# A change to a kernel

A Trainium2 kernel in raw Bass. Each change is traced through the code before it is run; then its result is given, and at the end why.

## The inputs

From the reference program:

~~~python
D_MODEL = 1024
BATCH = 1
SEQ = 512
DEPTH = 1
N_HEADS = 8
QK_NOPE_DIM = 64
QK_ROPE_DIM = 32
V_HEAD_DIM = 64
Q_LORA_RANK = 256
KV_LORA_RANK = 128
ATTN_WIDTH = N_HEADS * V_HEAD_DIM
CONV_WIDTH = 512
CONV_K = 3
N_BRANCH = 2
BRANCH_WIDTH = 512
D_FF = 2816
N_SUB = 3
ROPE_THETA = 10000.0
Q_BLOCK = 128
EPS = 1e-6
IN_COLS = Q_LORA_RANK + KV_LORA_RANK + QK_ROPE_DIM + 3 * CONV_WIDTH + N_BRANCH * D_MODEL
DEPTH_2 = 2
GRID_W = 64
CTX_LEN = 256
EXPAND = 2
D_INNER = EXPAND * D_MODEL
HG_HEAD_DIM = 128
HG_HEADS = D_INNER // HG_HEAD_DIM
HG_STREAMS = 5
FT_GROUPS = 8
FT_GROUP_DIM = D_INNER // FT_GROUPS
CHUNK = 64
N_MIXERS = 2
N_HGRN = (DEPTH_2 + 1) // 2
N_FOURIER = DEPTH_2 // 2
_drawn_inputs = setup_inputs
def setup_inputs(seed=0):
    out = dict(first_inputs(seed))
    for name, value in second_inputs(seed + 1).items():
        if name != "x":
            out[name + "_2"] = value
    return out
def setup_inputs(seed=0):
    import zlib
    import numpy as np
    out = dict(_drawn_inputs(seed))
    spreads = {}
    factors = {'b_ada': 2.951,
     'q_a_norm': 8.0,
     'kv_a_norm': 8.0,
     'q_norm_nope': 8.0,
     'k_norm_nope': 8.0,
     'q_norm_rope': 8.0,
     'k_norm_rope': 8.0,
     'ctx_2': 8.0,
     'c_ctx_2': 8.0,
     'ada_b_2': 7.52,
     'norm_g_2': 4.502,
     'hg_lb_logits_2': 8.0,
     'hg_norm_g_2': 8.0}
    for name, (base, spread) in spreads.items():
        noise = np.random.default_rng([zlib.crc32(name.encode()), seed]).standard_normal(out[name].shape)
        drawn = base * np.exp(spread * noise) if base else spread * noise
        out[name] = __import__('jax').numpy.asarray(drawn.astype(out[name].dtype))
    for name, factor in factors.items():
        out[name] = (out[name] * factor).astype(out[name].dtype)
    return out
~~~

## The kernel

This version passes the check below. Parts that the changes do not touch are left out, as marked.

~~~python
from contextlib import ExitStack
import numpy as np
import concourse.bass as bass
from concourse import mybir
ALU = mybir.AluOpType
ACT = mybir.ActivationFunctionType
AX = mybir.AxisListType
F32 = mybir.dt.float32
F32R = mybir.dt.float32r
I32 = mybir.dt.int32
U8 = mybir.dt.uint8
P = 128
T, TC = 512, 256
D = 1024
KD = D // P
FF = 2816
KF = FF // P
W2S = 3
# ... lines 19 to 21 left out
HG = 16
# ... lines 23 to 25 left out
ATT_SCALE = float((DN + DR) ** -0.5)
NEG = -3.0e38
RING = 3
LEAD = 2
N_FFN = 2 * KF + KD * W2S
N_IN = 4
N_CONV = 12
N_UP = 3
N_GB = 3 * KD
N_OUT = KD
S_FFN1 = 0
S_MIX = S_FFN1 + N_FFN
S_FFN2 = S_MIX + N_IN + N_CONV + N_UP + N_GB + N_OUT
S_HG = S_FFN2 + N_FFN
S_FT = S_HG + 6 * HG
# ... lines 41 to 43 left out
N_VEC = 17
COLS = {}
# ... lines 46 to 54 left out
def build(nc, ws, ada, colsd, constd, maskd, dftcd, dftsd, xd, ctxd, posd, out):
    with ExitStack() as ctx:
        def sem(name):
            return ctx.enter_context(nc.semaphore(name))
        def sb(name, shape, dt=F32, where=ctx):
            return where.enter_context(nc.sbuf_tensor(name, shape, dt))
        raw = sb("raw", [P, RING, D])
# ... lines 62 to 67 stand in the diff
        acc = sb("acc", [P, T])
        rs = sb("rs", [P, T])
        cols = sb("cols", [P, N_COLS])
        cst = sb("cst", [P, len(CONST), P])
        mod = cols[:, COLS["bias"][0]:COLS["bias"][0] + 8 * N_VEC]
        cact = sb("cact", [P, 24])
        coef = sb("coef", [P, 8])
        gain = sb("gain", [P, 8])
        red = sb("red", [P, 8])
        epsc = sb("epsc", [P, 1])
        nt = sb("nt", [P, 2, T])
        sil, s32 = nt[:, 0, :], nt[:, 1, :]
        with ExitStack() as ph:
            sH = sb("sH", [P, KF, T], F32R, ph)
# ... lines 82 to 87 stand in the diff
            pacc = sb("pacc", [P, 2, D], F32, ph)
        ps = ctx.enter_context(nc.psum_tensor("ps", [P, 8, T], F32))
        def col(name, i=0, n=1):
            return cols[:, COLS[name][0] + i:COLS[name][0] + i + n]
        def const(name):
            return cst[:, CONST[name], :]
        loaded = [sem(f"loaded{i}") for i in range(RING)]
        hi_ready = sem("hi_ready")
        lo_ready = sem("lo_ready")
        slot_done = sem("slot_done")
# ... lines 98 to 110 left out
        ada_r = sem("ada_r")
        sq_done = sem("sq_done")
        acc_step = sem("acc_step")
        ms_done = sem("ms_done")
        rs_step = sem("rs_step")
# ... lines 116 to 118 left out
        nl_done = sem("nl_done")
        sil_done = sem("sil_done")
        ffn_mul = sem("ffn_mul")
        ffn_h = sem("ffn_h")
# ... lines 123 to 128 stand in the diff
        def at(s, g=0, per=0):
            return s + g * per
        def split_hi(act, s, g=0, per=0):
            j, n = s % RING, at(s, g, per)
            act.wait_ge(loaded[j], at(16 * (s // RING + 1), g, 16 * per // RING))
            act.wait_ge(slot_done, n + 1)
            act.activation(wh[:, j, :], raw[:, j, :], ACT.Copy).then_inc(hi_ready, 1)
        def split_lo(dve, s, g=0, per=0):
            j, n = s % RING, at(s, g, per)
            dve.wait_ge(hi_ready, n + 1)
            dve.tensor_tensor(wl[:, j, :], raw[:, j, :], wh[:, j, :].bitcast(F32), ALU.subtract).then_inc(lo_ready, 1)
        def products(pe, o, a_hi, a_lo, b_hi, b_lo, start, stop, **kw):
            pe.matmul(o, a_hi, b_hi, start=start, stop=False, **kw)
            pe.matmul(o, a_hi, b_lo, start=False, stop=False, **kw)
            return pe.matmul(o, a_lo, b_hi, start=False, stop=stop, **kw)
        def slot_ready(pe, s, g=0, per=0):
            pe.wait_ge(lo_ready, at(s, g, per) + RING + 1)
        def wait_slot(eng, s, g=0, per=0):
            eng.wait_ge(slot_done, at(s, g, per) + RING + 1)
# ... lines 148 to 156 left out
        def gemm_pair(pe, banks, s, first, xh=hH, xl=hL):
            slot_ready(pe, s)
            slot_ready(pe, s + 1)
            for k in range(KD):
                w = slice(k * P, (k + 1) * P)
                pe.wait_ge(nh_done, first + k + 1)
                for u in range(2):
                    j, o = (s + u) % RING, ps[:, banks[u], :]
                    pe.matmul(o, wh[:, j, w], xh[:, k, :], start=k == 0, stop=False)
                    pe.matmul(o, wl[:, j, w], xh[:, k, :], start=False, stop=False)
                pe.wait_ge(nl_done, first + k + 1)
                for u in range(2):
                    last = pe.matmul(ps[:, banks[u], :], wh[:, (s + u) % RING, w], xl[:, k, :], start=False, stop=k == KD - 1)
            return last
# ... lines 171 to 174 left out
        def norm_pe(pe, m, bank, n=T):
            pe.wait_ge(acc_step, 8 * m + 8)
            pe.matmul(ps[:, bank, 0:n], const("ones"), acc[:, 0:n], start=True, stop=False)
            pe.wait_ge(sq_done, 8 * m + 8)
            pe.matmul(ps[:, bank, 0:n], const("ones"), sq[:, 0:n], start=False, stop=True).then_inc(ms_done, 1)
        def inv_rms_act(act, m, bank, n=T):
            act.wait_ge(ms_done, m + 1)
            act.activation(rs[:, 0:n], ps[:, bank, 0:n], ACT.Ln, bias=epsc[:, :], scale=1.0 / D).then_inc(rs_step, 1)
            act.wait_ge(rs_step, 2 * m + 1)
            act.activation(rs[:, 0:n], rs[:, 0:n], ACT.Exp, scale=-0.5).then_inc(rs_step, 1)
        def norm_act(act, m, bank, shift, n=T, dst=hH):
            inv_rms_act(act, m, bank, n)
            for k in range(KD):
                act.wait_ge(nt_done, 8 * m + k + 1)
                act.activation(dst[:, k, 0:n], nt[:, k % 2, 0:n], ACT.Identity, bias=shift[:, k:k + 1]).then_inc(nh_done, 1)
        def norm_gain(dve, m, w, scale):
            if m:
                dve.wait_ge(nt_done, 8 * m)
            dve.scalar_tensor_tensor(gain[:, :], scale, 1.0, w, ALU.add, ALU.mult).then_inc(gain_done, 1)
        def norm_dve(dve, m, shift, n=T, dh=hH, dl=hL, src=xT):
            dve.wait_ge(rs_step, 2 * m + 2)
            dve.wait_ge(gain_done, m + 1)
            def scaled(k):
                if 8 * m + k >= 2:
                    dve.wait_ge(nl_done, 8 * m + k - 1)
                dve.scalar_tensor_tensor(nt[:, k % 2, 0:n], src[:, k, 0:n], gain[:, k:k + 1], rs[:, 0:n],
                                         ALU.mult, ALU.mult).then_inc(nt_done, 1)
            scaled(0)
            for k in range(KD):
                if k + 1 < KD:
                    scaled(k + 1)
                dve.wait_ge(nh_done, 8 * m + k + 1)
                dve.scalar_tensor_tensor(dl[:, k, 0:n], nt[:, k % 2, 0:n], shift[:, k:k + 1],
                                         dh[:, k, 0:n].bitcast(F32), ALU.add, ALU.subtract).then_inc(nl_done, 1)
        def acc_clear(dve, m):
            if m:
                dve.wait_ge(ms_done, m)
            dve.memset(acc[:, :], 0.0).then_inc(acc_step, 1)
        def acc_add(dve, m, k, n=T):
            dve.wait_ge(sq_done, 8 * m + k + 1)
            dve.wait_ge(acc_step, 8 * m + k + 1)
            dve.tensor_tensor(acc[:, 0:n], acc[:, 0:n], sq[:, 0:n], ALU.add).then_inc(acc_step, 1)
        def square(act, m, k, src, n=T):
            act.wait_ge(acc_step, 8 * m + k + 1)
            act.activation(sq[:, 0:n], src, ACT.Square).then_inc(sq_done, 1)
        def resid_dve(dve, r, bank, o, m):
            dve.wait_ge(coef_done, 1)
            xo = xT[:, bass.ds(o, 1), :].rearrange("p a t -> p (a t)") if not isinstance(o, int) else xT[:, o, :]
            co = coef[:, bass.ds(o, 1)] if not isinstance(o, int) else coef[:, o:o + 1]
            dve.scalar_tensor_tensor(xo, ps[:, bank, :], co, xo, ALU.mult, ALU.add).then_inc(resid, 1)
        def pick(t, o):
            return t[:, o, :] if isinstance(o, int) else t[:, bass.ds(o, 1), :].rearrange("p a t -> p (a t)")
        def collect_pe(pe, job):
            pe.wait_ge(ada_step, 8 * job + 8 + ADA_RING)
            pe.wait_ge(ada_r, 3 * job + 6)
            for j in range(KD):
                last = pe.transpose(ps[:, 6 + j // 4, (j % 4) * P:(j % 4 + 1) * P], aacc[:, j * P:(j + 1) * P], const("ident"))
            last.then_inc(ada_t, 1)
        def collect_dve(dve, c, v):
            dve.wait_ge(ada_t, c + 1)
            if not (isinstance(c, int) and c == 0):
                dve.wait_ge(ada_r, 3 * c)
            for b in range(2):
                dve.tensor_reduce(red[:, 4 * b:4 * b + 4], ps[:, 6 + b, :].rearrange("p (j k) -> p j k", k=P),
                                  AX.X, ALU.add).then_inc(ada_r, 1)
            dve.wait_ge(ada_r, 3 * c + 2)
            if isinstance(v, int):
                dst = mod[:, 8 * v:8 * v + 8]
# ... lines 243 to 249 stand in the diff
            for u in range(2):
                gemm(pe, ps[:, 2 * p + u, :], s0 + 2 * p + u, g, 6, hH, hL).then_inc(slot_done, 1)
        def ffn_pe(pe, i, s0, m):
            pe.wait_ge(ffn_mul, KF * i + 1)
# ... lines 254 to 282 stand in the diff
                split_hi(act, s + LEAD, g, 6)
                wait_slot(act, s, g, 6)
                act.wait_ge(ffn_mul, KF * i + q + 3)
                act.activation(sil, ps[:, 2 * (p % 3), :], ACT.Silu).then_inc(sil_done, 1)
                split_hi(act, s + 1 + LEAD, g, 6)
                act.wait_ge(ffn_mul, KF * i + q + 4)
                act.activation(pick(sH, q), s32, ACT.Copy).then_inc(ffn_h, 1)
# ... lines 290 to 292 left out
            pair_last = KF - 1
            split_hi(act, s0 + 42 + LEAD)
            wait_slot(act, s0 + 42)
            act.wait_ge(ffn_mul, KF * i + pair_last + 3)
            act.activation(sil, ps[:, 0, :], ACT.Silu).then_inc(sil_done, 1)
            split_hi(act, s0 + 43 + LEAD)
# ... lines 299 to 312 stand in the diff
                split_lo(dve, s + 1 + LEAD, g, 6)
                if between:
                    between()
                dve.wait_ge(sil_done, KF * i + q + 1)
                wait_slot(dve, s + 1, g, 6)
                dve.wait_ge(ffn_l, KF * i + q + 1)
                dve.tensor_tensor(s32, sil, ps[:, 2 * p + 1, :], ALU.mult).then_inc(ffn_mul, 1)
# ... lines 320 to 358 stand in the diff
                pool.wait_ge(ada_step, 8 * job + k + 1)
                pool.dma_start(araw[:, k % ADA_RING, :], w).then_inc(ada_ld[k % ADA_RING], 16)
        def ada_sum(dve, job, c, lo, hi):
            per = KD // ADA_RING
            for k in range(lo, hi):
                dve.wait_ge(ada_ld[k % ADA_RING], 16 * per * job + 16 * (k // ADA_RING + 1))
                f = cact[:, c + k:c + k + 1]
                if k == 0:
                    dve.wait_ge(ada_t, job + 2)
                    dve.tensor_scalar(aacc[:, :], araw[:, 0, :], f, None, ALU.mult).then_inc(ada_step, 1)
                else:
                    dve.wait_ge(ada_step, 8 * job + k + ADA_RING)
                    dve.scalar_tensor_tensor(aacc[:, :], araw[:, k % ADA_RING, :], f, aacc[:, :],
                                             ALU.mult, ALU.add).then_inc(ada_step, 1)
        RB = (0, 2 * KD)
# ... lines 374 to 462 left out
        def values_pe(pe, h):
# ... lines 464 to 472 left out
            r = slice(64 * (h % 2), 64 * (h % 2) + 64)
            for n, j in enumerate(T_ORDER):
                pe.wait_ge(at_c, 4 * h + n + 1)
                last = pe.matmul(ps[r, 7, j * P:T], vT[:, j, h * DV:(h + 1) * DV], pt[:, h % 2, TOFF[j]:TOFF[j] + T - j * P],
                                 start=(n == 0), stop=(n == 3), skip_group_check=True)
            last.then_inc(at_o, 1)
        def mix_pe(pe):
            norm_pe(pe, 1, 7)
            spin_pe(pe, 0, B0)
            gemm_pair(pe, (0, 1), B0, 8).then_inc(slot_done, 2)
            for i in range(2, 4):
                gemm(pe, ps[:, i, :], B0 + i, 0, 0, hH, hL).then_inc(slot_done, 1)
            for i in range(4):
# ... lines 486 to 488 left out
                pe.matmul(ps[:, (7, 7, 0, 1)[i], :], const("bd_rope" if i == 3 else "ones"), csq[:, i % 2, :],
# ... lines 490 to 492 left out
            pe.matmul(ps[:, 2, :], const("rot"), c32[:, 3, :], start=True, stop=True).then_inc(kr_rot, 1)
# ... lines 494 to 568 left out
            for o in range(KD):
# ... lines 570 to 576 left out
                last.then_inc(slot_done, 1)
        def conv_gate_act(act, c):
            wait_slot(act, B_CONV[c] + 2)
            act.wait_ge(cv_step, 7 * c + 1)
            act.activation(cy[:, :], ps[:, CB_BANKS[c][2], :], ACT.Copy).then_inc(cv_g, 1)
        def conv_high_act(act, c):
            act.wait_ge(cv_step, 7 * c + 7)
            act.activation(ocH[:, c, :], cy[:, :], ACT.Copy).then_inc(cv_h, 1)
        def mix_act(act):
            norm_act(act, 1, 7, mod[:, 24:32])
            split_hi(act, B0 + LEAD)
            act.wait_ge(tb_step, 9)
            act.activation(sinT[:, :], cosT[:, :], ACT.Sin).then_inc(tb_sin, 1)
            act.activation(cosT[:, :], cosT[:, :], ACT.Abs).then_inc(tb_sin, 1)
            act.wait_ge(tb_step, 10)
            act.activation(cosT[:, :], cosT[:, :], ACT.Sin).then_inc(tb_sin, 1)
            for i in range(4):
                if i:
                    split_hi(act, B0 + i + LEAD)
                wait_slot(act, B0 + i)
                act.activation(c32[:, i, :], ps[:, i, :], ACT.Copy).then_inc(c_sq, 1)
                if i >= 2:
                    act.wait_ge(c_ms, i - 1)
                act.activation(csq[:, i % 2, :], ps[:, i, :], ACT.Square).then_inc(c_sq, 1)
# ... lines 601 to 639 left out
            for h in range(HEADS):
                for i in S_ORDER:
# ... lines 642 to 645 left out
                    act.activation(pr[:, h % 2, POFF[i]:POFF[i] + (i + 1) * P], ps[:, b, c0:c0 + (i + 1) * P], ACT.Exp,
                                   bias=st[:, h % 2, 4 + i:5 + i], scale=ATT_SCALE,
# ... lines 648 to 699 left out
        def mix_dve(dve):
# ... lines 701 to 804 left out
            with dve.Fori(0, 4) as g:
                for t in range(2):
# ... lines 807 to 817 left out
                    dve.tensor_tensor(pick(mL, o), cy[:, :], pick(mH, o).bitcast(F32), ALU.subtract).then_inc(gb_l, 1)
            for o in range(KD):
                split_lo(dve, B_OUT + o + LEAD)
                wait_slot(dve, B_OUT + o)
                dve.scalar_tensor_tensor(xT[:, o, :], ps[:, o, :], mod[:, 40 + o:41 + o], xT[:, o, :], ALU.mult, ALU.add).then_inc(resid, 1)
                if o < KD - 1:
                    acc_add(dve, 2, o)
        def mix_pool(pool):
            pool.wait_ge(rs_step, 4)
            pool.dma_start(sinT[:, :].bitcast(I32), posd.partition_broadcast(P)).then_inc(s_pos, 16)
        W = T + TC
# ... lines 829 to 836 stand in the diff
            sg_f = sb("sg_f", [P, 2, W], F32, ph)
            XL = sb("XL", [P, 2, W], F32, ph)
# ... lines 839 to 848 left out
            zs = sb("zs", [P, T], F32, ph)
# ... lines 850 to 865 stand in the diff
        h_sg = sem("h_sg")
# ... lines 867 to 911 left out
        def hg_slots(i):
            if isinstance(i, int):
                if i == 0:
                    return S_HG + 5, 0, {"f0": 0, "f1": 1, "q": 2, "z": 3, "v": 4}
# ... lines 916 to 940 stand in the diff
            j = s % RING
            for k in range(KD):
                w = slice(k * P, (k + 1) * P)
                last = products(pe, ps[:, bank, TC * half:TC * half + TC], wh[:, j, w], wl[:, j, w], hcH[:, k, :], hcL[:, k, :],
                                k == 0, k == KD - 1, skip_group_check=True)
            return last
# ... lines 947 to 982 left out
        def step_pe(pe, i, more, prev):
# ... lines 984 to 1050 left out
            if more:
                pe.wait_ge(h_q, at(2, i, 1))
                con_pe(pe, s + a["v"], 3, 0).then_inc(slot_done, 1)
            pe.wait_ge(h_st, at(8, i, 8))
            for c in range(4):
                r_ = slice(c * P, (c + 1) * P)
                pe.matmul(ps[:, 7, r_], vt6[:, c, :], scT[:, r_], start=(c == 0), stop=False, skip_group_check=True)
            for d in range(2):
                for c in range(4):
                    r_ = slice(c * P, (c + 1) * P)
# ... lines 1061 to 1080 stand in the diff
            con_pe(pe, s + 4, 3, 0).then_inc(slot_done, 1)
            pe.wait_ge(h_clear, 4)
            step_pe(pe, 0, True, False)
            with pe.Fori(1, HG - 1) as i:
# ... lines 1085 to 1137 left out
        def step_act(act, i, more, prev):
# ... lines 1139 to 1170 left out
            for c in range(3):
# ... lines 1172 to 1176 left out
                act.activation(dst, src, ACT.Copy).then_inc(h_kc, 1)
            split("v")
# ... lines 1179 to 1187 stand in the diff
            for d in range(2):
                if d:
                    split_hi(act, s + d + LEAD)
                gates_act(act, s + d, 0, 0, d)
            split_hi(act, s + 2 + LEAD)
# ... lines 1193 to 1203 left out
            act.activation(sq[:, :], ps[:, 7, :], ACT.Square).then_inc(h_os, 1)
            rms_act(act, last)
            split_hi(act, S_HG + 6 * HG - 1 + LEAD)
# ... lines 1207 to 1213 stand in the diff
            after(dve, h_xc, (2 * NL + 2) * n)
            for d in range(2):
                dve.tensor_scalar((XL[:, 0, :], XR[:, 1, :])[d], sg_f[:, d, :], hcol(lbc, 2, d, n), hcol(lbc, 1, d, n), ALU.mult, ALU.add).then_inc(h_in, 1)
                dve.tensor_scalar(fp[:, d, 0:W], sg_f[:, d, :], hcol(lbc, 1, d, n), hcol(lbc, 0, d, n), ALU.mult, ALU.add).then_inc(h_in, 1)
            dve.wait_ge(h_in, at(4, n, 4))
            dve.wait_ge(h_q, n + 1)
            dve.tensor_tensor(kd[:, :], XL[:, 0, 0:T], XR[:, 1, 0:T], ALU.add).then_inc(h_kd, 1)
# ... lines 1221 to 1315 left out
        def hg_dve(dve):
            dve.wait_ge(ada_r, 51)
# ... lines 1318 to 1325 stand in the diff
            dve.tensor_tensor(lbc[:, 0:2, :], lb.rearrange("p (r n) -> p r n", r=2),
                              lbc[:, 2, :].unsqueeze(1).broadcast_to([P, 2, 32]), ALU.subtract).then_inc(lb_step, 1)
            dve.wait_ge(lb_e, 1)
            dve.tensor_tensor(lbc[:, 2, :], lbc[:, 0, :], lbc[:, 1, :], ALU.add).then_inc(lb_step, 1)
# ... lines 1330 to 1334 left out
            dve.tensor_scalar(lbc[:, 1, :], lbc[:, 0, :], -1.0, 1.0, ALU.mult, ALU.add).then_inc(lb_step, 1)
            dve.tensor_scalar(lbc[:, 2, :], lbc[:, 0, :], 1.0, -1.0, ALU.mult, ALU.add).then_inc(lb_step, 1)
# ... lines 1337 to 1355 left out
            split_lo(dve, S_HG + 6 * HG - 1 + LEAD)
            yl_dve(dve, last)
# ... lines 1358 to 1364 stand in the diff
            rig = XR[:, 1:2, T:].rearrange("p d (b t) -> p d b t", t=2 * lv)[:, :, :, lv:2 * lv]
            if l:
                pool.wait_ge(h_xc, at(2 * l, n, 2 * NL + 2))
            pool.tensor_tensor(lef, lef, spread(blocks_of(l, T, TC, 1)[:, 0:1], lv), ALU.mult).then_inc(h_xc, 1)
            pool.tensor_tensor(rig, rig, spread(blocks_of(l, T, TC, 0)[:, 1:2], lv), ALU.mult).then_inc(h_xc, 1)
        def step_pool(pool, n):
            for l in range(NL):
                lv = 1 << l
                if l:
                    pool.wait_ge(h_f, at(l, n, NL))
                    pool.wait_ge(h_xr, at(l, n, NL))
                else:
                    pool.wait_ge(h_in, at(4, n, 4))
                pool.wait_ge(h_mg, at(3 * l + 3, n, 3 * NL))
                right = halves(XR[:, :, 0:T], lv)[1]
                pool.tensor_tensor(right, right, spread(blocks_of(l, 0, T, 0), lv), ALU.mult).then_inc(h_xr, 1)
                context_level(pool, n, l)
            pool.wait_ge(h_f, at(NL, n, NL))
# ... lines 1383 to 1389 stand in the diff
        with ExitStack() as ph:
            tcH = sb("tcH", [P, 2, TC], F32R, ph)
            tcL = sb("tcL", [P, 2, TC], F32R, ph)
            tsH = sb("tsH", [P, 8, TC], F32R, ph)
            tsL = sb("tsL", [P, 8, TC], F32R, ph)
# ... lines 1395 to 1428 left out
        def ft_in_pe(pe, s, i, first=None):
            if first is not None:
                gemm_pair(pe, (0, 1), s, first).then_inc(slot_done, 2)
            for u in range(2 if first is not None else 0, 4):
                gemm(pe, ps[:, u, :], s + u, i, 6, hH, hL).then_inc(slot_done, 1)
# ... lines 1434 to 1452 left out
        def ft_out_pe(pe, s, i, g):
            slot_ready(pe, s + 1, i, 6)
            pe.wait_ge(fy_l, at(2, g, 2))
            pe.wait_ge(fz_done, at(4, g, 2)) if not isinstance(g, int) or g < FG - 1 else None
            for o in range(KD):
                if o >= 4:
                    pe.wait_ge(resid, at(FT_R + o - 3, g, 8))
                w = slice(o * P, (o + 1) * P)
                for c in range(2):
                    j = (s + c) % RING
                    last = products(pe, ps[:, o % 4, :], wh[:, j, w], wl[:, j, w], fyH[:, c, :], fyL[:, c, :], c == 0, c == 1)
# ... lines 1464 to 1472 stand in the diff
            ft_tokens_pe(pe, 0)
            ft_in_pe(pe, S_FT + 4, 0)
            with pe.Fori(1, FG - 1) as i:
                ft_channels_pe(pe, i)
                ft_out_pe(pe, S_FT + 2, i, i - 1)
                ft_tokens_pe(pe, i)
                pe.wait_ge(resid, i * 8 + FT_R)
# ... lines 1480 to 1486 left out
        def ft_in_act(act, s, i, n, between=None):
# ... lines 1488 to 1499 left out
            for u in range(2):
# ... lines 1501 to 1503 left out
                act.wait_ge(fy_m, n * 2) if not isinstance(n, int) or n else None
                act.activation(fz[:, u, :], ps[:, 2 + u, :], ACT.Silu).then_inc(fz_done, 1)
        def ft_channels_act(act, i):
            for t in range(4):
                act.wait_ge(f1, at(t + 1, i, 4))
                if t == 0:
                    act.wait_ge(f2, i * 2) if not isinstance(i, int) or i else None
                act.activation(aH[:, t, :], ps[:, 4 + t, :], ACT.Copy).then_inc(fa_h, 1)
        def ft_tokens_act(act, i):
            for c in range(2):
                act.wait_ge(fy_m, at(c + 1, i, 2))
                if c == 0:
# ... lines 1516 to 1522 stand in the diff
                act.activation(dst, traw[:, FT_AT[n]:FT_AT[n + 1], :], ACT.Copy).then_inc(ft_th, 1)
            ft_in_act(act, S_FT, 0, 0, table)
            ft_channels_act(act, 0)
            ft_tokens_act(act, 0)
            ft_in_act(act, S_FT + 4, 0, 1)
# ... lines 1528 to 1534 left out
            s = S_FT + 2 + 6 * last
            split_hi(act, s + LEAD)
            ft_channels_act(act, last)
            split_hi(act, s + 1 + LEAD)
            ft_tokens_act(act, last)
# ... lines 1540 to 1546 stand in the diff
                if between:
                    between(u)
            wait_slot(dve, s + 1, i, 6)
            dve.wait_ge(fu_c, at(1, n, 1))
            dve.tensor_tensor(sd[:, 0, :], ps[:, 0, :], us[:, :], ALU.add).then_inc(fu_s, 1)
            dve.tensor_tensor(sd[:, 1, :], ps[:, 0, :], us[:, :], ALU.subtract).then_inc(fu_s, 1)
            dve.wait_ge(fu_s, at(2, n, 2))
            dve.wait_ge(fu_h, at(0, n, 1)) if not isinstance(n, int) or n else None
            dve.tensor_tensor(fd[:, :, 0, :], sd[:, :, 0:TC], sd[:, :, TC:T], ALU.add).then_inc(fu_f, 1)
            dve.tensor_tensor(fd[:, :, 1, :], sd[:, :, 0:TC], sd[:, :, TC:T], ALU.subtract).then_inc(fu_f, 1)
# ... lines 1557 to 1566 left out
        def ft_tokens_dve(dve, i):
            for c in range(2):
                dve.wait_ge(f2, at(c + 1, i, 2))
                dve.wait_ge(fz_done, at(c + 1, i, 2))
                if c == 0:
                    dve.wait_ge(fy_l, i * 2) if not isinstance(i, int) or i else None
                dve.tensor_tensor(by_parity(fy[:, c, :]), ps[:, 4 + c, :].rearrange("p (two m) -> p two m", two=2),
                                  by_parity(fz[:, c, :]), ALU.mult).then_inc(fy_m, 1)
            for c in range(2):
                dve.wait_ge(fy_h, at(c + 1, i, 2))
                dve.tensor_tensor(fyL[:, c, :], fy[:, c, :], fyH[:, c, :].bitcast(F32), ALU.subtract).then_inc(fy_l, 1)
        def ft_out_dve(dve, g, total=False):
            for o in range(KD):
                dve.wait_ge(fo, at(o + 1, g, 8))
# ... lines 1581 to 1591 stand in the diff
                dve.tensor_tensor(lo, traw[:, FT_AT[n]:FT_AT[n + 1], :], hi.bitcast(F32), ALU.subtract).then_inc(ft_tl, 1)
            ft_in_dve(dve, S_FT, 0, 0, table)
            ft_channels_dve(dve, 0)
            ft_tokens_dve(dve, 0)
            ft_in_dve(dve, S_FT + 4, 0, 1)
# ... lines 1597 to 1611 left out
        def ft_pool(pool):
            pool.wait_ge(resid, FT_R)
            for n in range(3):
                src = dftcd if n == 0 else dftsd[:, 4 * n - 4:4 * n, :]
                if n:
# ... lines 1617 to 1625 stand in the diff
            for k in range(KD):
                src_ready(pe, k)
                for a in range(4):
                    last = pe.transpose(ps[:, (5, 6)[k % 2], a * P:(a + 1) * P], xT[:, k, a * P:(a + 1) * P], const("ident"))
# ... lines 1630 to 1643 left out
        def _(sp):
# ... lines 1645 to 1659 left out
            for n in range(N_SLOTS // RING * RING, N_SLOTS):
                sp.wait_ge(lo_ready, n + 1)
                sp.dma_start(raw[:, n % RING, :], ws[n]).then_inc(loaded[n % RING], 16)
# ... lines 1663 to 1666 left out
        def _(pool):
            pool.memset(epsc[:, :], EPS).then_inc(setup, 1)
            pool.wait_ge(s_cact, 1)
            pool.wait_ge(rs_step, 2)
# ... lines 1671 to 1683 stand in the diff
        def _(act):
            act.wait_ge(s_small, 32)
            act.activation(cact[:, :], col("c", 0, 24), ACT.Silu).then_inc(s_cact, 1)
            act.preload_act_table_set(EXP_LN)
            act.wait_ge(setup, 1)
            for k in range(KD):
                act.wait_ge(xt_t, k + 1)
                act.activation(xT[:, k, :], ps[:, k % 4, :], ACT.Copy).then_inc(xt_c, 1)
                act.wait_ge(acc_step, k + 1)
                act.activation(sq[:, :], ps[:, k % 4, :], ACT.Square).then_inc(sq_done, 1)
# ... lines 1694 to 1705 left out
        def _(pe):
# ... lines 1707 to 1716 left out
            for v in range(2):
                pe.wait_ge(s_pacc, 8 * v + 8)
                if v:
                    pe.wait_ge(ada_r, 2)
# ... lines 1721 to 1726 left out
            norm_pe(pe, 2, 0)
            spin_pe(pe, 1, S_FFN2)
# ... lines 1729 to 1735 stand in the diff
            dve.sem_inc(lo_ready, RING)
            dve.sem_inc(h_ms, 1)
            dve.sem_inc(ada_step, ADA_RING)
            dve.sem_inc(ffn_mul, 3)
            dve.sem_inc(ffn_l, 1)
            dve.sem_inc(resid, 2)
# ... lines 1742 to 1790 left out
    at = QR + KVR
# ... lines 1792 to 1835 left out
def host_arrays(i):
# ... lines 1837 to 1839 left out
    ada = np.concatenate([a1, a2])
# ... lines 1841 to 1869 left out
    const = {"ident": np.eye(P, dtype=f), "ones": np.ones((P, P), f), "bd_even": blocks([64, 32, 32]),
# ... lines 1871 to 1897 left out
~~~

## The check

Each version is built for the chip and then run in the instruction-level simulator with its race detector on. The run must end, and the outputs must be finite and agree with the reference within bounds. A version can fail by a data race, a semaphore race, a deadlock, NaN or inf, wrong values, a read of memory that it has not written, or a refusal by the build. The simulator fills memory that was never written with NaN and refuses most reads of bytes that still belong to an earlier tile. The race detector takes semaphore waits and drains, with what follows from them, as order. Queue order serves between TensorE's matmuls and transposes, except in the row-tile case below; on another engine it does not order a compute instruction's write after an earlier compute instruction's read, whatever the distance. It also counts as data races, when nothing orders them, two engines on one PSUM bank and 32-partition quadrant, reads included; two matmuls from different row tiles of one tiling mode into one bank and quadrant; and two Pool instructions in which different Q7 cores both read or both write the same 16 partitions, the cores being counted from each operand's start partition. A wait on an engine's compute instruction covers its earlier compute instructions. Most reads of SBUF or PSUM bytes last written under another tensor's name are refused, padding included.

## Change 1, to the kernel above

~~~diff
--- before.py
+++ after.py
@@ -62,6 +62,13 @@
         wh = sb("wh", [P, RING, D], F32R)
         wl = sb("wl", [P, RING, D], F32R)
         xT = sb("xT", [P, KD, T])
+        with ExitStack() as ph:
+            cin = sb("cin", [P, 2, D], F32, ph)
+            cxT = sb("cxT", [P, KD, TC], F32, ph)
+            cxsq = sb("cxsq", [P, 2, TC], F32, ph)
+            cxacc = sb("cxacc", [P, TC], F32, ph)
+            cxrs = sb("cxrs", [P, TC], F32, ph)
+            cxgain = sb("cxgain", [P, 8], F32, ph)
         hH = sb("hH", [P, KD, T], F32R)
         hL = sb("hL", [P, KD, T], F32R)
         sq = sb("sq", [P, T])
@@ -82,6 +89,10 @@
             sL = sb("sL", [P, KF, T], F32R, ph)
             araw = sb("araw", [P, ADA_RING, D], F32, ph)
             aacc = sb("aacc", [P, D], F32, ph)
+        with ExitStack() as ph:
+            under = sb("under", [P, 2, KF, T], F32, ph)
+            hcH = sb("hcH", [P, KD, TC], F32R, ph)
+            hcL = sb("hcL", [P, KD, TC], F32R, ph)
         with ExitStack() as ph:
             xin = sb("xin", [P, 4, D], F32, ph)
             praw = sb("praw", [P, 8, D], F32, ph)
@@ -123,6 +134,17 @@
         ffn_l = sem("ffn_l")
         resid = sem("resid")
         coef_done = sem("coef_done")
+        s_ctx = sem("s_ctx")
+        cx_t = sem("cx_t")
+        cx_c = sem("cx_c")
+        cx_q = sem("cx_q")
+        cx_a = sem("cx_a")
+        cx_ms = sem("cx_ms")
+        cx_g = sem("cx_g")
+        cx_rs = sem("cx_rs")
+        cx_n = sem("cx_n")
+        cx_h = sem("cx_h")
+        cx_l = sem("cx_l")
         fin_t = sem("fin_t")
         fin_c = sem("fin_c")
         s_out = sem("s_out")
@@ -243,7 +265,8 @@
             else:
                 dst = mod.rearrange("p (v j) -> p v j", j=8)[:, bass.ds(v, 1), :].rearrange("p v j -> p (v j)")
             dve.tensor_tensor(dst, red[:, :], dst, ALU.add).then_inc(ada_r, 1)
-        JOBS = (7, 8)
+        FIRST_JOB = (0, 8)
+        JOB_STEPS = ((0, 2), (2, 3), (3, 4), (4, 5), (5, 6), (6, 7), (7, 8), (8, 8))
         def ffn_pair_pe(pe, i, s0, p, g):
             q = at(p, g, 3)
             pe.wait_ge(ffn_mul, KF * i + q + 1)
@@ -254,29 +277,33 @@
             gemm_pair(pe, (0, 1), s0, 8 * m).then_inc(slot_done, 2)
             for p in range(1, 3):
                 ffn_pair_pe(pe, i, s0, p, 0)
-            collect_pe(pe, JOBS[0] * i)
+            collect_pe(pe, FIRST_JOB[i])
             with pe.Fori(1, 7) as g:
                 for p in range(3):
                     ffn_pair_pe(pe, i, s0, p, g)
-                collect_pe(pe, at(JOBS[0] * i, g, 1))
+                collect_pe(pe, at(FIRST_JOB[i], g, 1))
             pe.wait_ge(ffn_mul, KF * i + 22)
             for u in range(2):
                 gemm(pe, ps[:, u, :], s0 + 42 + u, 0, 0, hH, hL).then_inc(slot_done, 1)
-            with pe.Fori(0, 4) as g:
-                for t in range(2):
-                    pe.wait_ge(resid, at(RB[i] + t + 1, g, 2))
-                    for w in range(W2S):
-                        s = s0 + 44 + 3 * t + w
-                        slot_ready(pe, s, g, 6)
-                        hi = min(KF, 8 * w + 8)
-                        pe.wait_ge(ffn_l, KF * i + hi + 1)
-                        for k in range(8 * w, hi):
-                            c = slice((k - 8 * w) * P, (k - 8 * w + 1) * P)
-                            last = products(pe, ps[:, 2 + t, :], wh[:, s % RING, c], wl[:, s % RING, c],
-                                            sH[:, k, :], sL[:, k, :], k == 0, k == KF - 1)
-                        last.then_inc(slot_done, 1)
-            if i == 1:
-                collect_pe(pe, 14)
+            for o in range(KD):
+                if i == 0 and o == 7:
+                    collect_pe(pe, 7)
+                if i == 1 and o in (1, 2):
+                    context_pe(pe, 4 * o - 4, 4 * o)
+                if i == 1 and o == 3:
+                    pe.wait_ge(cx_a, KD)
+                    pe.matmul(ps[:, 0, 0:TC], const("ones"), cxacc[:, :], start=True, stop=True).then_inc(cx_ms, 1)
+                pe.wait_ge(resid, RB[i] + o + 1)
+                for w in range(W2S):
+                    s = s0 + 44 + 3 * o + w
+                    slot_ready(pe, s)
+                    hi = min(KF, 8 * w + 8)
+                    pe.wait_ge(ffn_l, KF * i + hi + 1)
+                    for k in range(8 * w, hi):
+                        c = slice((k - 8 * w) * P, (k - 8 * w + 1) * P)
+                        last = products(pe, ps[:, 2 + o % 2, :], wh[:, s % RING, c], wl[:, s % RING, c],
+                                        sH[:, k, :], sL[:, k, :], k == 0, k == KF - 1)
+                    last.then_inc(slot_done, 1)
         def ffn_act(act, i, s0, m):
             def pair(p, g, s):
                 q = at(p, g, 3)
@@ -299,14 +326,17 @@
             act.wait_ge(ffn_mul, KF * i + pair_last + 4)
             act.activation(sH[:, pair_last, :], s32, ACT.Copy).then_inc(ffn_h, 1)
             act.preload_act_table_set(EXP_LN)
-            with act.Fori(0, 4) as g:
-                for t in range(2):
-                    for w in range(W2S):
-                        split_hi(act, s0 + 44 + 3 * t + w + LEAD, g, 6)
-                    o = at(t, g, 2)
-                    act.wait_ge(resid, RB[i] + o + 3)
-                    act.wait_ge(acc_step, 8 * (m + 1) + o + 1)
-                    act.activation(sq[:, :], pick(xT, o), ACT.Square).then_inc(sq_done, 1)
+            for o in range(KD):
+                for w in range(W2S):
+                    split_hi(act, s0 + 44 + 3 * o + w + LEAD)
+                if i == 1 and o in (1, 2):
+                    context_squares_act(act, 4 * o - 4, 4 * o)
+                if i == 1 and o == 3:
+                    context_rms_act(act)
+                if i == 1 and o in (4, 5):
+                    context_high_act(act, 4 * o - 16, 4 * o - 12)
+                act.wait_ge(resid, RB[i] + o + 3)
+                square(act, m + 1, o, xT[:, o, :])
         def ffn_dve(dve, i, s0, m):
             def pair(p, g, s, q, between=None):
                 split_lo(dve, s + LEAD, g, 6)
@@ -320,39 +350,88 @@
                 dve.wait_ge(ffn_h, KF * i + q + 1)
                 dve.tensor_tensor(pick(sL, q), s32, pick(sH, q).bitcast(F32), ALU.subtract).then_inc(ffn_l, 1)
             def three(g, c):
-                job = at(JOBS[0] * i, g, 1)
+                job = at(FIRST_JOB[i], g, 1)
                 for p in range(3):
                     pair(p, g, s0 + 2 * p, at(p, g, 3), lambda: ada_sum(dve, job, c, 3 * p, min(3 * p + 3, KD)))
                 collect_dve(dve, at(2, job, 1), at(2, job, 1))
-            with dve.Fori(0, 7 - i) as g:
+            with dve.Fori(0, (7, 5)[i]) as g:
                 three(g, 8 * i)
             if i == 1:
+                three(5, 16)
                 three(6, 16)
             pair(0, 0, s0 + 42, KF - 1)
-            dve.wait_ge(ada_r, (27, 48)[i])
+            dve.wait_ge(ada_r, (27, 51)[i])
             if i:
                 dve.wait_ge(resid, RB[i] + 2)
             dve.tensor_scalar(coef[:, :], mod[:, 8 * (6 * i + 2):8 * (6 * i + 3)], 0.5, None, ALU.mult).then_inc(coef_done, 1)
             acc_clear(dve, m + 1)
             dve.wait_ge(coef_done, CB[i] + 1)
-            if i == 1:
-                ada_sum(dve, 14, 16, 0, KD)
-            def down(g, t):
+            for o in range(KD):
                 for w in range(W2S):
-                    split_lo(dve, s0 + 44 + 3 * t + w + LEAD, g, 6)
-                o = at(t, g, 2)
-                wait_slot(dve, s0 + 44 + 3 * t + 2, g, 6)
-                co = coef[:, o:o + 1] if isinstance(o, int) else coef[:, bass.ds(o, 1)]
-                dve.scalar_tensor_tensor(pick(xT, o), ps[:, 2 + t, :], co, pick(xT, o), ALU.mult, ALU.add).then_inc(resid, 1)
-            with dve.Fori(0, 3) as g:
-                for t in range(2):
-                    down(g, t)
-                    acc_add(dve, m + 1, at(t, g, 2))
-            down(3, 0)
-            acc_add(dve, m + 1, 6)
-            down(3, 1)
-            if i == 1:
-                collect_dve(dve, 16, 16)
+                    split_lo(dve, s0 + 44 + 3 * o + w + LEAD)
+                if i == 0:
+                    ada_sum(dve, 7, 8, *JOB_STEPS[o])
+                    if o == 7:
+                        collect_dve(dve, 9, 9)
+                if i == 1 and o in (1, 2):
+                    context_acc_dve(dve, 4 * o - 4, 4 * o)
+                if i == 1 and o in (4, 5):
+                    context_norm_dve(dve, 4 * o - 16, 4 * o - 12)
+                wait_slot(dve, s0 + 44 + 3 * o + 2)
+                dve.scalar_tensor_tensor(xT[:, o, :], ps[:, 2 + o % 2, :], coef[:, o:o + 1], xT[:, o, :],
+                                         ALU.mult, ALU.add).then_inc(resid, 1)
+                if o < KD - 1:
+                    acc_add(dve, m + 1, o)
+        def context_pe(pe, lo, hi):
+            if lo == 0:
+                pe.wait_ge(s_ctx, 16)
+            for k in range(lo, hi):
+                if k >= 4:
+                    pe.wait_ge(cx_q, k - 3)
+                for a in range(2):
+                    last = pe.transpose(ps[:, 4 + k % 4, a * P:(a + 1) * P], cin[:, a, k * P:(k + 1) * P], const("ident"))
+                last.then_inc(cx_t, 1)
+        def context_squares_act(act, lo, hi):
+            for k in range(lo, hi):
+                act.wait_ge(cx_t, k + 1)
+                act.activation(cxT[:, k, :], ps[:, 4 + k % 4, 0:TC], ACT.Copy).then_inc(cx_c, 1)
+                if k >= 2:
+                    act.wait_ge(cx_a, k - 1)
+                act.activation(cxsq[:, k % 2, :], ps[:, 4 + k % 4, 0:TC], ACT.Square).then_inc(cx_q, 1)
+        def context_acc_dve(dve, lo, hi):
+            for k in range(lo, hi):
+                dve.wait_ge(cx_q, k + 1)
+                if k == 0:
+                    dve.tensor_copy(cxacc[:, :], cxsq[:, 0, :]).then_inc(cx_a, 1)
+                else:
+                    dve.wait_ge(cx_a, k)
+                    dve.tensor_tensor(cxacc[:, :], cxacc[:, :], cxsq[:, k % 2, :], ALU.add).then_inc(cx_a, 1)
+        def context_rms_act(act):
+            act.wait_ge(cx_ms, 1)
+            act.activation(cxrs[:, :], ps[:, 0, 0:TC], ACT.Ln, bias=epsc[:, :], scale=1.0 / D).then_inc(cx_rs, 1)
+            act.wait_ge(cx_rs, 1)
+            act.activation(cxrs[:, :], cxrs[:, :], ACT.Exp, scale=-0.5).then_inc(cx_rs, 1)
+        def context_high_act(act, lo, hi):
+            for k in range(lo, hi):
+                act.wait_ge(cx_n, k + 1)
+                act.activation(hcH[:, k, :], nt[:, k % 2, 0:TC], ACT.Identity, bias=mod[:, 120 + k:121 + k]).then_inc(cx_h, 1)
+        def context_norm_dve(dve, lo, hi):
+            if lo == 0:
+                dve.scalar_tensor_tensor(cxgain[:, :], mod[:, 128:136], 1.0, col("norm_g2", 0, 8), ALU.add, ALU.mult).then_inc(cx_g, 1)
+                dve.wait_ge(cx_g, 1)
+                dve.wait_ge(cx_rs, 2)
+            def scaled(k):
+                if k >= 2:
+                    dve.wait_ge(cx_l, k - 1)
+                dve.scalar_tensor_tensor(nt[:, k % 2, 0:TC], cxT[:, k, :], cxgain[:, k:k + 1], cxrs[:, :],
+                                         ALU.mult, ALU.mult).then_inc(cx_n, 1)
+            scaled(lo)
+            for k in range(lo, hi):
+                if k + 1 < hi:
+                    scaled(k + 1)
+                dve.wait_ge(cx_h, k + 1)
+                dve.scalar_tensor_tensor(hcL[:, k, :], nt[:, k % 2, 0:TC], mod[:, 120 + k:121 + k],
+                                         hcH[:, k, :].bitcast(F32), ALU.add, ALU.subtract).then_inc(cx_l, 1)
         def ada_load(pool, job, v, src):
             for k in range(KD):
                 w = src[v * 8 + k] if isinstance(v, int) else src.rearrange("(v k) p n -> v k p n", k=8)[bass.ds(v, 1), k].rearrange("v p n -> (v p) n")
@@ -829,8 +908,6 @@
         NL = len(LEVELS)
         F_AT = [2 * W - (2 * W >> l) for l in range(NL + 1)]
         with ExitStack() as ph:
-            hcH = sb("hcH", [P, KD, TC], F32R, ph)
-            hcL = sb("hcL", [P, KD, TC], F32R, ph)
             mask32 = sb("mask32", [P, NL + 1, P], I32, ph)
             mask = sb("mask", [P, NL + 1, P], U8, ph)
             lbc = sb("lbc", [P, 3, 32], F32, ph)
@@ -850,16 +927,7 @@
             y32 = sb("y32", [P, T], F32, ph)
             yH = sb("yH", [P, T], F32R, ph)
             yL = sb("yL", [P, T], F32R, ph)
-        with ExitStack() as ph:
-            sb("hole_h", [P, 2 * KD * TC], F32, ph)
-            sb("hole_m", [P, 2 * (NL + 1) * P], I32, ph)
-            sb("hole_l", [P, 96], F32, ph)
-            cin = sb("cin", [P, 2, D], F32, ph)
-            cxT = sb("cxT", [P, KD, TC], F32, ph)
-        s_ctx = sem("s_ctx")
         s_mask = sem("s_mask")
-        cx_t = sem("cx_t")
-        cx_c = sem("cx_c")
         lb_step = sem("lb_step")
         lb_e = sem("lb_e")
         h_clear = sem("h_clear")
@@ -916,25 +984,6 @@
                 if i == HG - 1:
                     return S_HG + 4 + 6 * i, 0, {"w": 0}
             return S_HG + 4, i, {"f0": 0, "f1": 1, "w": 2, "q": 3, "z": 4, "v": 5}
-        def context_pe(pe, lo, hi):
-            for k in range(lo, hi):
-                if k >= 4:
-                    pe.wait_ge(sq_done, 32 + k - 3)
-                for a in range(2):
-                    last = pe.transpose(ps[:, 4 + k % 4, a * P:(a + 1) * P], cin[:, a, k * P:(k + 1) * P], const("ident"))
-                last.then_inc(cx_t, 1)
-        def context_act(act):
-            for k in range(KD):
-                act.wait_ge(cx_t, k + 1)
-                act.activation(cxT[:, k, :], ps[:, 4 + k % 4, 0:TC], ACT.Copy).then_inc(cx_c, 1)
-                square(act, 4, k, ps[:, 4 + k % 4, 0:TC], TC)
-            norm_act(act, 4, 6, mod[:, 120:128], TC, hcH)
-        def context_dve(dve):
-            acc_clear(dve, 4)
-            for k in range(KD - 1):
-                acc_add(dve, 4, k, TC)
-            norm_gain(dve, 4, col("norm_g2", 0, 8), mod[:, 128:136])
-            norm_dve(dve, 4, mod[:, 120:128], TC, hcH, hcL, cxT)
         def lat_pe(pe, s, r, bank):
             return gemm(pe, ps[:, bank, :], s, r, 6, hH, hL)
         def con_pe(pe, s, bank, half):
@@ -1061,20 +1110,15 @@
                     last = pe.matmul(ps[:, 7, r_], stS[:, d, c, :], (XR[:, 0, r_], XL[:, 1, r_])[d], start=False, stop=(d == 1 and c == 3), skip_group_check=True)
             last.then_inc(h_o, 1)
         def hg_pe(pe):
-            norm_pe(pe, 3, 2)
-            pe.wait_ge(ada_r, 51)
-            pe.wait_ge(s_ctx, 16)
-            context_pe(pe, 0, 4)
+            norm_pe(pe, 3, 6)
             s = S_HG
-            gemm_pair(pe, (0, 1), s, 24)
-            context_pe(pe, 4, KD)
-            norm_pe(pe, 4, 6, TC)
-            lat_pe(pe, s + 2, 0, 3)
-            pe.wait_ge(nl_done, 40)
-            con_pe(pe, s, 2, 0).then_inc(slot_done, 1)
-            pe.wait_ge(h_sg, 2)
-            con_pe(pe, s + 1, 2, 1).then_inc(slot_done, 1)
-            pe.drain().then_inc(slot_done, 1)
+            pe.wait_ge(cx_l, KD)
+            pe.wait_ge(resid, RB[1] + 2 + KD)
+            for u in range(2):
+                slot_ready(pe, s + u)
+                con_pe(pe, s + u, 2, u)
+            gemm_pair(pe, (0, 1), s, 24).then_inc(slot_done, 2)
+            lat_pe(pe, s + 2, 0, 3).then_inc(slot_done, 1)
             lat_pe(pe, s + 3, 0, 4).then_inc(slot_done, 1)
             lat_pe(pe, s + 4, 0, 5)
             pe.wait_ge(h_q, 1)
@@ -1179,9 +1223,8 @@
             if more:
                 value_act(act, s + a["v"], r, i + 1)
         def hg_act(act):
-            norm_act(act, 3, 2, mod[:, 72:80])
+            norm_act(act, 3, 6, mod[:, 72:80])
             split_hi(act, S_HG + LEAD)
-            context_act(act)
             act.wait_ge(lb_step, 2)
             act.activation(lbc[:, 0:2, :], lbc[:, 0:2, :], ACT.Exp).then_inc(lb_e, 1)
             s = S_HG
@@ -1207,7 +1250,7 @@
             y_act(act, last)
             for k in range(KD):
                 act.wait_ge(resid, HG_R + 8 * last + k + 1)
-                square(act, 5, k, xT[:, k, :])
+                square(act, 4, k, xT[:, k, :])
         def init_dve(dve, n):
             dve.wait_ge(h_sg, at(4, n, 4))
             after(dve, h_o, n)
@@ -1318,8 +1361,7 @@
             norm_gain(dve, 3, col("norm_g2", 0, 8), mod[:, 80:88])
             norm_dve(dve, 3, mod[:, 72:80])
             split_lo(dve, S_HG + LEAD)
-            context_dve(dve)
-            acc_clear(dve, 5)
+            acc_clear(dve, 4)
             lb = col("lb", 0, 64)
             dve.tensor_tensor(lbc[:, 2, :], lb[:, 0:32], lb[:, 32:64], ALU.max).then_inc(lb_step, 1)
             dve.wait_ge(lb_step, 1)
@@ -1358,7 +1400,7 @@
             for o in range(KD):
                 out_dve(dve, last, o)
                 if o:
-                    acc_add(dve, 5, o - 1)
+                    acc_add(dve, 4, o - 1)
         def context_level(pool, n, l):
             lv = 1 << l
             lef = XL[:, 0:1, T:].rearrange("p d (b t) -> p d b t", t=2 * lv)[:, :, :, 0:lv]
@@ -1383,7 +1425,6 @@
             context_level(pool, n, NL)
         def hg_pool(pool):
             pool.wait_ge(rs_step, 8)
-            pool.dma_start(cin[:, :, :], ctxd.rearrange("(a p) d -> p a d", p=P)).then_inc(s_ctx, 16)
             pool.dma_start(mask32[:, :, :], maskd).then_inc(s_mask, 16)
             with pool.Fori(0, HG) as n:
                 step_pool(pool, n)
@@ -1464,9 +1505,9 @@
                 last.then_inc(fo, 1)
             pe.drain().then_inc(slot_done, 2)
         def ft_pe(pe):
-            norm_pe(pe, 5, 0)
+            norm_pe(pe, 4, 0)
             spin_pe(pe, 1, S_FT)
-            ft_in_pe(pe, S_FT, 0, 40)
+            ft_in_pe(pe, S_FT, 0, 32)
             pe.wait_ge(ft_tl, 1)
             ft_channels_pe(pe, 0)
             pe.wait_ge(ft_tl, 3)
@@ -1516,7 +1557,7 @@
                     act.wait_ge(fo, i * 8) if not isinstance(i, int) or i else None
                 act.activation(fyH[:, c, :], fy[:, c, :], ACT.Copy).then_inc(fy_h, 1)
         def ft_act(act):
-            norm_act(act, 5, 0, mod[:, 96:104])
+            norm_act(act, 4, 0, mod[:, 96:104])
             def table(n):
                 act.wait_ge(s_ft, 16 * (n + 1))
                 dst = tcH[:, :, :] if n == 0 else tsH[:, 4 * n - 4:4 * n, :]
@@ -1540,7 +1581,7 @@
             act.preload_act_table_set(EXP_LN)
             for o in range(KD):
                 act.wait_ge(resid, FT_R + 8 * last + o + 1)
-                square(act, 6, o, xT[:, o, :])
+                square(act, 5, o, xT[:, o, :])
         def ft_in_dve(dve, s, i, n, between=None):
             for u in range(2):
                 split_lo(dve, s + u + LEAD, i, 6)
@@ -1581,11 +1622,11 @@
                 dve.scalar_tensor_tensor(xT[:, o, :], ps[:, o % 4, :], mod[:, 112 + o:113 + o], xT[:, o, :],
                                          ALU.mult, ALU.add).then_inc(resid, 1)
                 if total and o:
-                    acc_add(dve, 6, o - 1)
+                    acc_add(dve, 5, o - 1)
         def ft_dve(dve):
-            norm_gain(dve, 5, col("norm_g2", 8, 8), mod[:, 104:112])
-            norm_dve(dve, 5, mod[:, 96:104])
-            acc_clear(dve, 6)
+            norm_gain(dve, 4, col("norm_g2", 8, 8), mod[:, 104:112])
+            norm_dve(dve, 4, mod[:, 96:104])
+            acc_clear(dve, 5)
             def table(n):
                 dve.wait_ge(ft_th, n + 1)
                 hi, lo = (tcH[:, :, :], tcL[:, :, :]) if n == 0 else (tsH[:, 4 * n - 4:4 * n, :], tsL[:, 4 * n - 4:4 * n, :])
@@ -1617,9 +1658,9 @@
                     pool.wait_ge(s_ft, 16 * n)
                 pool.dma_start(traw[:, FT_AT[n]:FT_AT[n + 1], :], src).then_inc(s_ft, 16)
         def final_act(act):
-            inv_rms_act(act, 6, 4)
+            inv_rms_act(act, 5, 4)
         def final_dve(dve):
-            dve.wait_ge(rs_step, 14)
+            dve.wait_ge(rs_step, 12)
             for k in range(KD):
                 dve.scalar_tensor_tensor(xT[:, k, :], xT[:, k, :], col("final_g", k), rs[:, :], ALU.mult, ALU.mult).then_inc(xf_done, 1)
         def finish_pe(pe):
@@ -1671,13 +1712,16 @@
             pool.wait_ge(gain_done, 1)
             with pool.Fori(0, 7) as j:
                 ada_load(pool, j, j, ada[16:72])
+            ada_load(pool, 7, 0, ada[72:120])
             mix_pool(pool)
             pool.wait_ge(rs_step, 6)
             pool.wait_ge(gain_done, 3)
-            with pool.Fori(7, 13) as j:
+            with pool.Fori(8, 13) as j:
                 ada_load(pool, j, j - 7, ada[72:120])
             for j in range(2):
                 ada_load(pool, 13 + j, j, ada[72:120])
+            pool.wait_ge(slot_done, S_FFN2 + 44 + RING)
+            pool.dma_start(cin[:, :, :], ctxd.rearrange("(a p) d -> p a d", p=P)).then_inc(s_ctx, 16)
             hg_pool(pool)
             ft_pool(pool)
         @block.scalar
@@ -1729,7 +1773,7 @@
             ffn_pe(pe, 1, S_FFN2, 2)
             hg_pe(pe)
             ft_pe(pe)
-            norm_pe(pe, 6, 4)
+            norm_pe(pe, 5, 4)
             finish_pe(pe)
         @block.vector
         def _(dve):
~~~

### Trace

1. The diff in order.
- Overlay after `xT`: `cin` 8 KiB, `cxT` 8 KiB, `cxsq` 2 KiB, `cxacc` 1 KiB, `cxrs` 1 KiB, `cxgain` 32 B, over `hH`/`hL`.
- `under` plus `hcH`, `hcL`, over the tail of the `sH` phase.
- New `cx_*` semaphores; `FIRST_JOB`, `JOB_STEPS`.
- FFN down loops unrolled on PE, ACT and DVE. Job 7 moves into FFN1; the context norm moves into FFN2, with banks 4-7 and 0.
- New context helpers. `hcH`/`hcL` leave the hg phase and the old holes go.
- `hg_pe` is reordered, with the norm in bank 6.
- Norm indices 5 and 6 become 4 and 5; rs_step 14 becomes 12.
- Pool loads job 7 early and `cin` after the FFN2 up slots.

2. Is `cin` loaded while `hH` is still read? Pool waits `slot_done >= S_FFN2 + 44 + RING`. `wait_slot(s)` asks for s+RING+1, so this means slot S_FFN2+43 is finished, the last up projection. PE had waited `nl_done` for each k, so the DVE reads of `hH` are also behind it. ACT writes `cxT` and `cxsq` after `cx_t`, and PE's transposes follow its last `hH`/`hL` matmul. `cxacc` is written after `cx_q`. `cxgain` comes at o=4, after DVE's `wait_slot` on down slots. All ordered.

3. Return of `hH`/`hL` in norm 3. ACT writes `hH[:,0]` after `nt_done` 25, a DVE instruction later than every `cxT` read. DVE writes `hL[:,0]` (over `cxsq`), `hL[:,1]` (over `cxacc`, `cxrs`) and `hL[:,2]` (over `cxgain`) after `nh_done` 25 and up. ACT got there by waiting on a later DVE increment, so DVE's own earlier reads are covered by a wait and not by queue order. PE's reads of `cin` and `cxacc` precede `cx_t` and `cx_ms`, both awaited by ACT. Every `hH`/`hL` slice is rewritten whole before it is read.

4. `hcH`/`hcL` placement: `under` is 2·22·512·4 = 90112 bytes, exactly `sH` plus `sL`. The pair therefore covers `araw` and, depending on ADA_RING, perhaps `aacc`, never the down projection's operands. Is `araw` idle? Jobs 8 to 14 end in `three(6,16)`, whose `collect_dve(16)` brings `ada_r` to 17·3 = 51, awaited before `coef`. ACT writes `hcH` after `cx_n`, later on DVE; DVE writes `hcL` after `cx_h`. The job DMAs were awaited through `ada_ld`. Closed for the start.

5. Do hg tensors run over `hcH`, which `con_pe` reads on every head? They now start at the phase base and must fit 88 KiB. Visible ones: `sg_f` and `XL` 6 KiB each, `zs` 2, three y tensors 6, the masks and `lbc` a few KiB. Lines 839 to 848 are left out, so the sum cannot be formed; nothing printed comes near 88 KiB.

6. Job counts. FFN1: jobs 0-6 leave ada_t = 2+7 = 9 and ada_r = 27. `ada_sum(7)` at k=0 waits ada_t 9, met. `JOB_STEPS` covers k 0,1 at o=0, then one per o, with k=7 at o=6. PE's `collect_pe(7)` at o=7 waits ada_step 64+ADA_RING and ada_r 27, both met before DVE blocks on o=7. `collect_dve(9,9)` waits ada_t 10 and leaves ada_r 30. Pool's job 7 uses v=0 of `ada[72:120]`, as mod vector 9 did before. FFN2: job 8 waits ada_r 30; Fori 0..4 gives jobs 8-12 with c=8; the Python calls give 13 and 14 with c=16; job 14 waits ada_r 48. Pool loads exactly these.

7. Down loop. Does it deadlock around the context? Relative slots at o=1 are 47,48,49. ACT splits 49,50,51, where 51 needs slot 48 done. PE first does transposes k=0..3, which need only `s_ctx`, then 47 and 48, so 51 clears. ACT squares k=2 wait cx_a 1, given by DVE in its own o=1. PE at o=2, k=4..7, waits cx_q 1..4, supplied by ACT at o=1, then goes on. At o=3 cx_a 8 comes from DVE's o=2; ACT's Ln waits cx_ms. At o=4 DVE waits cx_rs 2, from ACT's o=3; at k=0..3 `cx_n`, `cx_h` and `cx_l` alternate, and scaled(2) waits cx_l 1. At o=5 scaled(4) waits cx_l 3, met. At o=7 resid 16+10 with the pre-increment of 2 is the eighth update of FFN2, and no acc_add follows, leaving acc_step at 32 after norm 3's eight.

8. PSUM. At o=0 PE waits ffn_l 22+22+1 = 45; with the initial 1, this is the last up pair on DVE. It covers the Silu reads of banks 0 and 4 and the collection reads of banks 6 and 7. Hence the transposes into 4-7 and the ones matmul into bank 0 collide with nobody. k=4 rewrites bank 4 after cx_q 1, behind both ACT reads. Banks 2 and 3 are guarded by resid o+1, meaning update o-2 is complete. The skill's PSUM page makes bank × quadrant the unit, and these waits order whole banks.

9. `nt` reuse. `s32` and `sil` were last read before `ffn_l` 45. The first context write to `nt` follows cx_rs 2, which follows PE's wait on it. Norm 3 writes `nt` after rs_step 8, which goes through acc_step 32, later on DVE than the context reads. Closed.

10. `hg_pe`. Slots S_HG and S_HG+1 are split at o=7, w=1,2: 44+21+1+2 = 68 = N_FFN. `con_pe` uses bank 2 after resid 26 and cx_l 8. Half 1's start clears has_written bits, not data, as the skill's PSUM page says, and half 0 is complete by then. `gemm_pair` increments slot_done by 2; both users of each slot precede it. Lat banks 3, 4 and 5 are free by resid 26 and by the norm chain. Slot S_HG+3 needs slot S_HG done, which it is before `lat_pe(s+3)`. Removing the wait on h_sg 2 loses nothing, because both halves are written before any reader is released.

11. Indices: norm 4 uses nh/nl from 32 and acc_clear waits ms_done 4; the final norm 5 gives rs_step 12. `mask32` still waits rs_step 8, beyond the last `sH` read. Activation functions Ln, Exp, Identity, Square and Copy follow the EXP_LN preload. Each operand is legal: fp32 PSUM writes, and Pool touches no PSUM.

12. Forecast: no fault found. The riskiest new access is `cin` landing on `hH`, closed by `pool.wait_ge(slot_done, S_FFN2 + 44 + RING)`. The residual doubt is the unseen size of the hg phase beneath `hcH`. A pass is expected.

Verdict before the run: it passes the check (chance of passing: 82 in 100).

### Result

The version failed with a data race.

~~~text
PsumBankConflict: PSUM bank conflict (core 0): DVE READ(ps) and the earlier PE WRITE(ps) both use PSUM bank 7, partitions 0-31, and nothing orders them: the earlier instruction is PE instruction #1711 and engine DVE is only synchronized with PE instructions through #1692.
Prior Instruction I-3337 :  PE Matmult wait:S[acc_step]>=16 out=[dt.float32@ps_set+3584:[[4096, 128], [1, 512]]] in=[dt.float32@acc_set:[[512, 128], [1, 512]], dt.float32@cst_set+128:[[1024, 128], [1, 128]]] start_tensor_calc=True stop_tensor_calc=False tile_size=(128, 128) tile_position=(0, 0) 
Current Instruction I-8001 : DVE TensorReduce out=[dt.float32@red_set+4:[[8, 128], [1, 4]]] in=[dt.float32@ps_set+3584:[[4096, 128], [128, 4], [1, 128]]] op=AluOpType.add axis=AxisListType.X  update:S[ada_r]++1
~~~

## Trying a fix

The message: the DVE bank 7 reduce (`red_set+4`, so b=1) is not ordered against PE #1711, the `acc` matmul of `norm_pe(pe, 1, 7)`, which waits `acc_step>=16`. DVE gives that sixteenth step in `acc_add(dve, m + 1, 6)` at o=6. The change puts `collect_dve(dve, 9, 9)` after it, at o=7. After transposing job 7, PE needs only split weights before `mix_pe`, so the norm may overwrite bank 7 unread. #1692 fits slot w=1, known through `split_hi`: the 18 products of w=2 separate it from #1711. PE must wait for both reduces. Earlier collections leave `ada_r` 27, the reduces make 28 and 29, and the add, which waits 29, makes 30. Waiting 29 at the head of `mix_pe` covers banks 6 and 7 and keeps the collection where the change put it.

~~~diff
--- before.py
+++ after.py
@@ -557,4 +557,5 @@
             last.then_inc(at_o, 1)
         def mix_pe(pe):
+            pe.wait_ge(ada_r, 29)
             norm_pe(pe, 1, 7)
             spin_pe(pe, 0, B0)
~~~

Count 29 is reached only after both reductions of job 7, so neither norm matmul can overtake the bank 7 read. The reductions need only `ada_t` 10, which PE has issued already, so no cycle forms. The add's increment follows DVE's own wait for 29, so the new wait brings no semaphore race. What remains is a later fault hidden so far, in the FFN2 context work, the reordered `hg_pe`, or the space beneath `hcH`. Chance of passing: 79 in 100.

The patched version passed the check.

The pass confirms that PE's missing wait on `ada_r` caused the race; the patched version was not run on a chip. The patch cures it by holding the `acc` matmul until both reductions are done. The `sq` matmul was already ordered: `sq_done` 16 needs the square of chunk 7, which waits for the update that DVE makes after the collection. Holding `acc_add(dve, m + 1, 6)` back until after `collect_dve(dve, 9, 9)` would serve too. "PE needs only split weights" is too narrow: `pe.wait_ge(resid, RB[i] + o + 1)` also stands there, met by an earlier update. "The reductions need only `ada_t` 10" is too narrow as well: DVE reaches them only after the `split_lo` calls of o=7, which need PE slots up to `S_FFN1 + 66`, and after the loads and sums of job 7. PE has issued those slots before the new wait, and no part of this waits for the norm, so the conclusion that no cycle forms stands.

## Why change 1 failed

The check and the Trainium skill's PSUM page decide: two engines on one bank and quadrant need order. Before the change every FFN1 collection preceded `acc_clear`, so norm 1's `acc_step` wait covered it. On a chip the page gives `PSUM_COLLISION` and wrong reads if they overlap, and a matmul landing first would replace the transposes. The hazard is real, though whether timing exposes it was not run.

The trace in hindsight. Step 6 stopped short. It followed `collect_pe(7)` and `collect_dve(9,9)` through `ada_step`, `ada_t` and `ada_r`, then closed on counts without asking who writes banks 6 and 7 next. Step 8, headed PSUM, opens with "At o=0 PE waits ffn_l 22+22+1 = 45", so it examined only FFN2. Its conclusion that "these waits order whole banks" does not cover FFN1. Step 12's "no fault found" rests on that gap, and it looked for the risk in `cin` and in the hg phase instead.

The clue was in the kernel as it stood: `dve.wait_ge(ada_r, (27, 48)[i])` stands before `acc_clear`, and the change keeps the 27 while adding a collection after it. The late FFN2 collection had its own shield, `norm_pe(pe, 3, 2)` in another bank and then `pe.wait_ge(ada_r, 51)`. The moved FFN1 collection received no such wait until the patched version.

To carry over. When an access to a PSUM bank is moved, find the accesses of other engines to the same bank and quadrant on both sides of its new place, reads included. Check that each is ordered with it by a wait, direct or through other waits. For a moved read, an increment that the next writer waits for must come after that read.
